# A change to a kernel

A Trainium2 kernel in Tile. Each change is traced through the code before it is run; then its result is given, and at the end why.

## The inputs

From the reference program:

~~~python
D_MODEL = 1024
BATCH = 1
SEQ = 512
DEPTH = 1
DEC_BATCH = 1
DEC_SEQ = 64
PAST_LEN = 1024
CHUNK = 64
Q_BLOCK = 128
FOX_HEADS = 8
FOX_DIM = 64
MLA_HEADS = 8
MLA_NOPE = 64
MLA_ROPE = 32
MLA_VDIM = 64
Q_LORA = 384
KV_LORA = 256
D_FF = 2816
CONV_W = 3
ROPE_THETA = 10000.0
EPS = 1e-6
NEG = -1e30
FOX_W = FOX_HEADS * FOX_DIM
MLA_W = MLA_HEADS * MLA_VDIM
D_MIX = FOX_W + MLA_W
IN_SIZES = [FOX_W, FOX_W, FOX_W, FOX_HEADS, Q_LORA, KV_LORA, MLA_ROPE]
D_IN = sum(IN_SIZES)
IN_SPLIT_POINTS = [int(s) for s in np.cumsum(IN_SIZES)[:-1]]
kernel_name = "fox_mla_hybrid_convffn_stream_step"
_drawn_inputs = setup_inputs
def setup_inputs(seed: int = 0) -> dict:
    key = jax.random.key(seed)
    ks = jax.random.split(key, 32)
    f32 = jnp.float32
    nrm = lambda k, s: jax.random.normal(k, s, f32)
    return {
        "x_prompt": nrm(ks[0], (BATCH, SEQ, D_MODEL)),
        "x_sample": nrm(ks[1], (DEC_BATCH, DEC_SEQ, D_MODEL)),
        "cache_fox_k": nrm(ks[2], (DEPTH, DEC_BATCH, PAST_LEN, FOX_HEADS, FOX_DIM)),
        "cache_fox_v": nrm(ks[3], (DEPTH, DEC_BATCH, PAST_LEN, FOX_HEADS, FOX_DIM)),
        "cache_fox_logf": jax.nn.log_sigmoid(2.0 + 0.5 * nrm(ks[4], (DEPTH, DEC_BATCH, PAST_LEN, FOX_HEADS))),
        "cache_mla_latent": nrm(ks[5], (DEPTH, DEC_BATCH, PAST_LEN, KV_LORA)),
        "cache_mla_krope": nrm(ks[6], (DEPTH, DEC_BATCH, PAST_LEN, MLA_ROPE)),
        "state_ffn_conv": nrm(ks[7], (DEPTH, DEC_BATCH, CONV_W - 1, 2 * D_FF)),
        "attn_norm": 1.0 + 0.05 * nrm(ks[8], (DEPTH, D_MODEL)),
        "w_in": nrm(ks[9], (DEPTH, D_MODEL, D_IN)) * D_MODEL ** -0.5,
        "b_forget": 2.0 + 0.5 * nrm(ks[10], (DEPTH, FOX_HEADS)),
        "q_norm": 1.0 + 0.05 * nrm(ks[11], (DEPTH, Q_LORA)),
        "w_q_up": nrm(ks[12], (DEPTH, Q_LORA, MLA_HEADS * (MLA_NOPE + MLA_ROPE))) * Q_LORA ** -0.5,
        "kv_norm": 1.0 + 0.05 * nrm(ks[13], (DEPTH, KV_LORA)),
        "w_uk": nrm(ks[14], (DEPTH, KV_LORA, MLA_HEADS, MLA_NOPE)) * KV_LORA ** -0.5,
        "w_uv": nrm(ks[15], (DEPTH, KV_LORA, MLA_HEADS, MLA_VDIM)) * KV_LORA ** -0.5,
        "w_out": nrm(ks[16], (DEPTH, D_MIX, D_MODEL)) * D_MIX ** -0.5,
        "ffn_norm": 1.0 + 0.05 * nrm(ks[17], (DEPTH, D_MODEL)),
        "w_up": nrm(ks[18], (DEPTH, D_MODEL, 2 * D_FF)) * D_MODEL ** -0.5,
        "conv_w": nrm(ks[19], (DEPTH, CONV_W, 2 * D_FF)) * CONV_W ** -0.5,
        "conv_b": 0.01 * nrm(ks[20], (DEPTH, 2 * D_FF)),
        "w_down": nrm(ks[21], (DEPTH, D_FF, D_MODEL)) * D_FF ** -0.5,
        "final_norm": 1.0 + 0.05 * nrm(ks[22], (D_MODEL,)),
    }
def setup_inputs(seed=0):
    import zlib
    import numpy as np
    out = dict(_drawn_inputs(seed))
    spreads = {}
    factors = {'cache_fox_logf': 6.426, 'cache_mla_krope': 2.818, 'q_norm': 8.0, 'conv_b': 7.972}
    for name, (base, spread) in spreads.items():
        noise = np.random.default_rng([zlib.crc32(name.encode()), seed]).standard_normal(out[name].shape)
        drawn = base * np.exp(spread * noise) if base else spread * noise
        out[name] = __import__('jax').numpy.asarray(drawn.astype(out[name].dtype))
    for name, factor in factors.items():
        out[name] = (out[name] * factor).astype(out[name].dtype)
    return out
~~~

## The kernel

This version passes the check below.

~~~python
import numpy as np
import concourse.bacc as bacc
import concourse.bass as bass
import concourse.tile as tile
from concourse import mybir
from concourse.bass_utils import run_bass_kernel_spmd
F32 = mybir.dt.float32
F32R = mybir.dt.float32r
BF16 = mybir.dt.bfloat16
PSUM = bass.MemoryType.PSUM
AF = mybir.ActivationFunctionType
ALU = mybir.AluOpType
AX = mybir.AxisListType
P = 128
D, NP, NS = 1024, 512, 64
T = NP + NS
PAST = 1024
KEYS = PAST + NS
FF = 2816
NCH = FF // P
GROUPS = ((0, 8), (8, 15), (15, 22))
EPS = 1e-6
NEG = -1e30
FOX_SCALE = 64 ** -0.5
MLA_SCALE = 96 ** -0.5
SCH = ((0, 384), (384, 384), (768, 320))
C_GA, C_GF, C_GL, C_GQ, C_GKV = 0, 8, 16, 24, 27
C_CW, C_CB, C_ST = 29, 29 + 132, 29 + 176
N_PAR = 29 + 176 + 88
K_ID, K_MF, K_MM, K_M2, K_SEL = 0, 128, 256, 384, 448
N_CON = 448 + 8
MEM = {}
def build(nc, tc, io):
    from contextlib import ExitStack
    es = ExitStack()
    pool = es.enter_context(tc.tile_pool(name="sb", bufs=1))
    psp = es.enter_context(tc.tile_pool(name="ps", bufs=1, space=PSUM))
    V, S, G, PE = nc.vector, nc.scalar, nc.gpsimd, nc.tensor
    def f(ap):
        return ap.bitcast(F32)
    def sb(shape, dt, tag, bufs, name=None):
        n = int(np.prod(shape[1:])) * (2 if dt == BF16 else 4)
        MEM[tag] = max(MEM.get(tag, 0), bufs * ((n + 31) // 32 * 32))
        return pool.tile(shape, dt, tag=tag, bufs=bufs, name=name or tag)
    def raw():
        return sb([P, 580], F32, "raw", 9)
    def mixt():
        return sb([P, T], F32, "mix", 8)
    def xst():
        return sb([P, 2, T], F32R, "xs", 8)
    def small(n=1):
        return sb([P, 4], F32, "small", 24)
    banks = {"g": 3, "s": 2, "t": 2, "o": 1}
    rot = []
    def bank(tag):
        return psp.tile([P, 512], F32, tag=tag, bufs=banks[tag], name=tag)
    def psg():
        if ffn[0]:
            if len(rot) < 2:
                rot.extend("ggsstgto")
            return bank(rot.pop(0)), bank(rot.pop(0))
        return bank("g"), bank("g")
    ffn = [False]
    def pss():
        return bank("s")
    def pst():
        return bank("t")
    def pso():
        return bank("o")
    x_in = []
    for kc in range(8):
        xt = raw()
        (nc.sync if kc % 2 == 0 else nc.scalar).dma_start(xt[:, :T], io["xT"][:, kc, :])
        x_in.append(xt)
    par = sb([P, N_PAR], F32, "par", 1)
    G.dma_start(par, io["par"])
    con = sb([P, 1152], F32, "sp", 1)
    G.dma_start(con[:, :N_CON], io["con"])
    bf = sb([8, 1], F32, "bf", 1)
    G.dma_start(bf, io["b_f"])
    ident = sb([P, P], F32, "ident", 1)
    V.tensor_copy(ident, con[:, K_ID:K_ID + P])
    ones = sb([P, P], F32, "ones", 1)
    V.memset(ones, 1.0)
    bfc = sb([P, 448], BF16, "bfc", 1)
    V.tensor_copy(bfc, con[:, 0:448])
    identb, mfox, mmla, mfs = bfc[:, 0:128], bfc[:, 128:256], bfc[:, 256:384], bfc[:, 384:448]
    sel = sb([40, 8], F32, "sel", 1)
    V.tensor_copy(sel, con[0:40, K_SEL:K_SEL + 8])
    def wload(src, width):
        r = sb([P, 1024], F32, "wr", 2)
        n = src.shape[-1]
        nc.sync.dma_start(r[:, :n], src)
        hl = sb([P, 2, 1024], F32R, "wh", 2)
        S.activation(hl[:, 0, :width], r[:, :width], AF.Copy)
        V.tensor_tensor(hl[:, 1, :width], r[:, :width], f(hl[:, 0, :width]), op=ALU.subtract)
        return hl
    HA = ((0, 288), (288, 288))
    HB = ((0, 256), (256, 320))
    def gemm(ps, M, hl, acts, halves, base=0):
        n = len(acts)
        for kc in range(n):
            for pi, (wi, xi) in enumerate(((0, 1), (0, 0), (1, 0))):
                for hf, (o, w) in enumerate(halves):
                    PE.matmul(ps[hf][:M, :w], lhsT=hl[:, wi, base + kc * M:base + (kc + 1) * M],
                              rhs=acts[kc][:, xi, o:o + w],
                              start=(kc == 0 and pi == 0), stop=(kc == n - 1 and pi == 2))
    def evac(op, dst, ps, r=slice(0, P)):
        for hf, (o, w) in enumerate(HA):
            op(dst[:, o:o + w], ps[hf][r, :w], slice(o, o + w))
    def sumsq(tiles):
        acc = None
        for t in tiles:
            s = raw()[:, :T]
            S.activation(s, t, AF.Square)
            if acc is None:
                acc = s
            else:
                V.tensor_tensor(acc, acc, s, op=ALU.add)
        ps = psg()
        for hf, (o, w) in enumerate(HA):
            PE.matmul(ps[hf][:, :w], lhsT=ones, rhs=acc[:, o:o + w], start=True, stop=True)
        return ps
    def rstd(tiles, n, out):
        ps = sumsq(tiles)
        v = raw()[:, :T]
        evac(lambda d, p, c: V.tensor_scalar(d, p, 1.0 / n, EPS, op0=ALU.mult, op1=ALU.add), v, ps)
        y = raw()[:, :T]
        S.activation(y, v, AF.Ln)
        S.activation(y, y, AF.Exp, scale=-0.5)
        a = raw()[:, :T]
        V.tensor_tensor(a, y, y, op=ALU.mult)
        V.scalar_tensor_tensor(a, a, -0.5, v, op0=ALU.mult, op1=ALU.mult)
        V.scalar_tensor_tensor(out, a, 1.5, y, op0=ALU.add, op1=ALU.mult)
    def split_scaled(dst, src, g):
        S.activation(dst[:, 0], src, AF.Copy, scale=g)
        V.scalar_tensor_tensor(dst[:, 1], src, g, f(dst[:, 0]), op0=ALU.mult, op1=ALU.subtract)
    xhl = []
    for kc in range(8):
        t = xst()
        split_scaled(t, x_in[kc][:, :T], par[:, C_GA + kc:C_GA + kc + 1])
        xhl.append(t)
    R = sb([P, T], F32, "R", 1)
    rstd([t[:, :T] for t in x_in], D, R)
    def in_tile(u, M=P):
        hl = wload(io["w_in"][u], 1024)
        ps = psg()
        gemm(ps, M, hl, xhl, HA)
        return ps
    SWAP = list(range(16, 32)) + list(range(16))
    def rope(dst, src, n):
        cos = raw()[:n, :T]
        nc.sync.dma_start(cos, io["cos"][:n])
        sin = raw()[:n, :T]
        nc.sync.dma_start(sin, io["sin"][:n])
        sw = raw()[:n, :T]
        V.stream_shuffle(sw, src, SWAP)
        G.tensor_tensor(sw, sw, sin, op=ALU.mult)
        V.tensor_tensor(dst, src, cos, op=ALU.mult)
        V.tensor_tensor(dst, dst, sw, op=ALU.add)
    hl = wload(io["w_krf"], 8 * 72)
    ps = psg()
    gemm(ps, 72, hl, xhl, HA)
    krraw = raw()[:32, :T]
    evac(lambda d, p, c: V.tensor_tensor(d, p, R[0:32, c], op=ALU.mult), krraw, ps, slice(0, 32))
    z = raw()[:8, :T]
    evac(lambda d, p, c: V.tensor_tensor(d, p, R[32:40, c], op=ALU.mult), z, ps, slice(32, 40))
    V.tensor_scalar(z, z, bf, None, op0=ALU.add)
    mn = raw()[:8, :T]
    V.scalar_tensor_tensor(mn, z, -1.0, z, op0=ALU.mult, op1=ALU.min)
    e = raw()[:8, :T]
    S.activation(e, mn, AF.Exp)
    up = raw()[:8, :T]
    V.tensor_scalar(up, e, 1.0, None, op0=ALU.add)
    V.tensor_scalar(mn, up, 1.0, None, op0=ALU.subtract)
    V.tensor_tensor(e, e, mn, op=ALU.subtract)
    S.activation(up, up, AF.Ln)
    V.tensor_tensor(up, up, e, op=ALU.add)
    logf = raw()[:8, :T]
    V.scalar_tensor_tensor(logf, z, 0.0, up, op0=ALU.min, op1=ALU.subtract)
    G.dma_start(io["o_logf"], logf)
    zero8 = sb([8, 2 * T], F32, "qr", 1)
    G.memset(zero8, 0.0)
    fp = raw()[:8, :T]
    V.tensor_tensor_scan(fp[:, :NP], logf[:, :NP], zero8[:, :NP], 0.0, op0=ALU.add, op1=ALU.add)
    Fh = sb([8, T], F32R, "mix", 8)
    Fl = sb([8, T], F32R, "mix", 8)
    V.tensor_copy(Fh[:, :NP], fp[:, :NP])
    V.tensor_tensor(Fl[:, :NP], fp[:, :NP], f(Fh[:, :NP]), op=ALU.subtract)
    lc = sb([8, 1152], F32, "sp", 1)
    G.dma_start(lc[:, :PAST], io["logf_c"])
    fs = sb([8, 1152], F32, "spt", 1)
    V.tensor_tensor_scan(fs[:, :PAST], lc[:, :PAST], zero8[:, :PAST], 0.0, op0=ALU.add, op1=ALU.add)
    V.tensor_tensor_scan(fs[:, PAST:KEYS], logf[:, NP:T], zero8[:, :NS], fs[:, PAST - 1:PAST], op0=ALU.add, op1=ALU.add)
    Fs = sb([40, 1152], F32R, "cf", 1)
    G.memset(f(Fs), 0.0)
    V.tensor_copy(Fs[0:8, :KEYS], fs[:, :KEYS])
    V.tensor_tensor(Fs[32:40, :KEYS], fs[:, :KEYS], f(Fs[0:8, :KEYS]), op=ALU.subtract)
    kr = raw()[:32, :T]
    rope(kr, krraw, 32)
    G.dma_start(io["o_kr"], kr)
    KR = sb([96, NP], F32R, "KR", 1)
    S.activation(KR[0:32], kr[:, :NP], AF.Copy)
    V.tensor_tensor(KR[32:64], kr[:, :NP], f(KR[0:32]), op=ALU.subtract)
    S.activation(KR[64:96], kr[:, :NP], AF.Copy)
    krs = sb([32, NS], F32, "krs", 1)
    G.tensor_copy(krs, kr[:, NP:T])
    def softmax_tail(rows, p, nm, W, src):
        sm = small()
        S.activation(p, src, AF.Exp, bias=nm, accum_out=sm[:, 0:1])
        V.reciprocal(sm[:, 1:2], sm[:, 0:1])
        G.tensor_scalar(p, p, sm[:, 1:2], 1.0, op0=ALU.mult, op1=ALU.mult)
    def head_tile():
        return sb([P, 4, T], F32R, "A", 2)
    def make_v(vraw):
        t = pst()
        for j in range(4):
            PE.transpose(t[:, j * P:(j + 1) * P], vraw[:, j * P:(j + 1) * P], ident)
        vt = sb([P, 8, 2, 64], F32R, "v", 2)
        tv = t.rearrange("p (a d) -> p a d", d=64)
        S.activation(vt[:, :, 0, :], tv, AF.Copy)
        V.tensor_tensor(vt[:, :, 1, :], tv, f(vt[:, :, 0, :]), op=ALU.subtract)
        return vt
    PTO = (0, 1024, 1792, 2304)
    def attend(score, mask, vt, hh, mix):
        ps_ = []
        for i in range(4):
            W = P * (i + 1)
            N = max(256, W)
            s = pss()
            score(i, s, N)
            PE.matmul(s[:, P * i:W], lhsT=identb, rhs=mask, start=False, stop=True)
            nm = small()
            V.reduce_max(nm[:, 0:1], s[:, :W], axis=AX.X, negate=True)
            p = sb([P, W], F32, f"p{i}", 1)
            softmax_tail(P, p, nm[:, 0:1], W, s[:, :W])
            ps_.append(p)
        pt = sb([P, 2816], F32R, "B", 2)
        pts = []
        for j in range(4):
            w = P * (4 - j)
            t = pst()
            for i in range(j, 4):
                PE.transpose(t[:, P * (i - j):P * (i - j + 1)], ps_[i][:, P * j:P * (j + 1)], ident)
            full = max(256, w)
            ptj = pt[:, PTO[j]:PTO[j] + 2 * full].rearrange("p (a b) -> p a b", a=2)
            off = full - w
            if off:
                G.memset(f(ptj[:, :, 0:off]), 0.0)
            S.activation(ptj[:, 0, off:], t[:, :w], AF.Copy)
            V.tensor_tensor(ptj[:, 1, off:], t[:, :w], f(ptj[:, 0, off:]), op=ALU.subtract)
            pts.append(ptj)
        o = pso()
        for j in range(4):
            q0 = min(P * j, 256)
            for a in range(2):
                PE.matmul(o[:, q0:], lhsT=vt[:, 2 * j + hh].rearrange("p a d -> p (a d)"), rhs=pts[j][:, a, :],
                          start=(j == 0 and a == 0), stop=(j == 3 and a == 1))
        lo = sb([64, NP], F32, "lo", 1)
        S.activation(lo, o[64:128], AF.Copy)
        V.tensor_tensor(mix[64 * hh:64 * hh + 64, :NP], o[0:64], lo, op=ALU.add)
    def block_diag(qraw):
        qb = sb([P, P], F32, "qb", 1)
        G.memset(qb, 0.0)
        V.tensor_copy(qb[0:64, 0:64], qraw[0:64, NP:T])
        V.tensor_copy(qb[64:128, 64:128], qraw[64:128, NP:T])
        return qb
    def sample_softmax(score):
        sp = sb([P, 1152], F32, "sp", 1)
        mx = small()
        for c, (o, w) in enumerate(SCH):
            s = pss()
            score(c, s, o, w)
            V.tensor_scalar(sp[:, o:o + w], s[:, :w], 1.0, None, op0=ALU.mult, op1=ALU.max, accum_out=mx[:, c:c + 1])
        nm = small()
        V.reduce_max(nm[:, 0:1], mx[:, 0:3], axis=AX.X, negate=True)
        softmax_tail(P, sp[:, :KEYS], nm[:, 0:1], KEYS, sp[:, :KEYS])
        spt = sb([P, 9, P], F32, "spt", 1)
        for g in range(3):
            t = pst()
            n = 4 if g < 2 else 1
            for j in range(n):
                b = 4 * g + j
                w = min(P, KEYS - P * b)
                PE.transpose(t[:w, P * j:P * (j + 1)], sp[:, P * b:P * b + w], ident)
            if g < 2:
                V.tensor_copy(spt[:, 4 * g:4 * g + 4, :], t.rearrange("p (a b) -> p a b", a=4))
            else:
                V.tensor_copy(spt[0:64, 8, :], t[0:64, 0:P])
        return spt
    def pv_sample(out, v, spt):
        for j in range(9):
            k = min(P, KEYS - P * j)
            PE.matmul(out, lhsT=v[:k, j, :], rhs=spt[:k, j, :], start=(j == 0), stop=(j == 8))
    def diag_out(mix, o):
        S.activation(mix[0:64, NP:T], o[0:64, 0:64], AF.Copy)
        S.activation(mix[64:128, NP:T], o[64:128, 64:128], AF.Copy)
    def copy_p(dst, src):
        G.tensor_scalar(dst, f(src), 1.0, 1.0, op0=ALU.mult, op1=ALU.mult)
    mixes = []
    def fox_gemm(p):
        ps = in_tile(p)
        k = raw()
        evac(lambda d, p, c: V.tensor_tensor(d, p, R[:, c], op=ALU.mult), k, ps)
        G.dma_start(io["o_k"][p], k[:, :T])
        ps = in_tile(4 + p)
        q = raw()
        evac(lambda d, p, c: V.scalar_tensor_tensor(d, p, FOX_SCALE, R[:, c], op0=ALU.mult, op1=ALU.mult), q, ps)
        ps = in_tile(8 + p)
        v = raw()
        evac(lambda d, p, c: V.tensor_tensor(d, p, R[:, c], op=ALU.mult), v, ps)
        G.dma_start(io["o_v"][p], v[:, :T])
        return q, k, v
    def q_stack(st, qraw, hh):
        r = slice(64 * hh, 64 * hh + 64)
        o = slice(64 - 64 * hh, 128 - 64 * hh)
        S.activation(st[r, 0, :NP], qraw[r, :NP], AF.Copy)
        V.tensor_tensor(st[o, 0, :NP], qraw[r, :NP], f(st[r, 0, :NP]), op=ALU.subtract)
        return r, o
    def fox_pair(p, q, k, v):
        vt = make_v(v)
        mix = mixt()
        mixes.append(mix)
        for hh in range(2):
            h = 2 * p + hh
            st = head_tile()
            r, o = q_stack(st, q, hh)
            copy_p(st[0:64, 1, :NP], st[r, 0, :NP])
            G.memset(f(st[64:66, 1, :NP]), -1.0)
            S.activation(st[r, 2, :NP], k[r, :NP], AF.Copy)
            copy_p(st[o, 2, :NP], st[r, 2, :NP])
            V.tensor_tensor(st[0:64, 3, :NP], k[r, :NP], f(st[r, 2, :NP]), op=ALU.subtract)
            nc.sync.dma_start(f(st[64:65, 3, :NP]), f(Fh[h:h + 1, :NP]))
            nc.sync.dma_start(f(st[65:66, 3, :NP]), f(Fl[h:h + 1, :NP]))
            def score(i, s, N, st=st):
                c = slice(P * i, P * (i + 1))
                PE.matmul(s[:, :N], lhsT=st[:, 0, c], rhs=st[:, 2, :N], start=True, stop=False)
                PE.matmul(s[:, :N], lhsT=st[0:66, 1, c], rhs=st[0:66, 3, :N], start=False, stop=False)
            attend(score, mfox, vt, hh, mix)
        sk = sb([P, 1152], F32, "sk", 2)
        nc.sync.dma_start(sk[:, :PAST], io["k_c"][p])
        V.tensor_copy(sk[:, PAST:KEYS], k[:, NP:T])
        sv = sb([P, 9, P], F32, "sv", 2)
        nc.sync.dma_start(sv[:, 0:8, :], io["v_c"][p])
        t = pst()
        PE.transpose(t[:64, :P], v[:, NP:T], ident)
        V.tensor_copy(sv[0:64, 8, :], t[0:64, :P])
        qb = block_diag(q)
        sl = sb([40, P], F32R, "sl", 1)
        for hh in range(2):
            V.tensor_copy(sl[:, 64 * hh:64 * hh + 64], sel[:, 2 * p + hh:2 * p + hh + 1].to_broadcast([40, 64]))
        def score(c, s, o, w):
            PE.matmul(s[:, :w], lhsT=qb, rhs=sk[:, o:o + w], start=True, stop=False)
            PE.matmul(s[:, :w], lhsT=sl, rhs=Fs[0:40, o:o + w], start=False, stop=(c < 2))
            if c == 2:
                PE.matmul(s[:, 256:320], lhsT=identb, rhs=mfs, start=False, stop=True)
        spt = sample_softmax(score)
        o = pso()
        pv_sample(o[:, :P], sv, spt)
        diag_out(mix, o)
    for p in range(4):
        fox_pair(p, *fox_gemm(p))
    Rc = raw()[:, :T]
    craw = []
    for a in range(2):
        ps = in_tile(12 + a)
        c = raw()[:, :T]
        evac(lambda d, p, c: V.tensor_tensor(d, p, R[:, c], op=ALU.mult), c, ps)
        craw.append(c)
    rstd(craw, 256, Rc)
    chl = []
    ctok = [sb([P, 9, P], F32, "sv", 2) for _ in range(2)]
    cT = [sb([P, 1152], F32, "sk", 2) for _ in range(2)]
    for a in range(2):
        g = par[:, C_GKV + a:C_GKV + a + 1]
        V.scalar_tensor_tensor(craw[a], craw[a], g, Rc, op0=ALU.mult, op1=ALU.mult)
        G.dma_start(io["o_lat"][a], craw[a])
        t = xst()
        S.activation(t[:, 0], craw[a], AF.Copy)
        V.tensor_tensor(t[:, 1], craw[a], f(t[:, 0]), op=ALU.subtract)
        chl.append(t)
        nc.sync.dma_start(cT[a][:, :PAST], io["c_T"][:, a, :])
        V.tensor_copy(cT[a][:, PAST:KEYS], craw[a][:, NP:T])
        nc.sync.dma_start(ctok[a][:, 0:8, :], io["c_tok"][:, a])
        tp = pst()
        PE.transpose(tp[:64, :P], craw[a][:, NP:T], ident)
        V.tensor_copy(ctok[a][0:64, 8, :], tp[0:64, :P])
    krc = sb([32, 1152], F32, "spt", 1)
    nc.sync.dma_start(krc[:, :PAST], io["kr_T"])
    V.tensor_copy(krc[:, PAST:KEYS], krs)
    KS = sb([96, 1152], F32R, "cf", 1)
    S.activation(KS[0:32, :KEYS], krc[:, :KEYS], AF.Copy)
    V.tensor_tensor(KS[32:64, :KEYS], krc[:, :KEYS], f(KS[0:32, :KEYS]), op=ALU.subtract)
    S.activation(KS[64:96, :KEYS], krc[:, :KEYS], AF.Copy)
    qcr = []
    for a in range(3):
        ps = in_tile(14 + a)
        c = raw()[:, :T]
        evac(lambda d, p, c: V.tensor_tensor(d, p, R[:, c], op=ALU.mult), c, ps)
        qcr.append(c)
    Rq = raw()[:, :T]
    rstd(qcr, 384, Rq)
    qhl = []
    for a in range(3):
        V.scalar_tensor_tensor(qcr[a], qcr[a], par[:, C_GQ + a:C_GQ + a + 1], Rq, op0=ALU.mult, op1=ALU.mult)
        t = xst()
        S.activation(t[:, 0], qcr[a], AF.Copy)
        V.tensor_tensor(t[:, 1], qcr[a], f(t[:, 0]), op=ALU.subtract)
        qhl.append(t)
    def q_up(u):
        hl = wload(io["w_qu"][u], 384)
        ps = psg()
        gemm(ps, P, hl, qhl, HA)
        q = raw()[:, :T]
        evac(lambda d, p, c: S.activation(d, p, AF.Copy, scale=MLA_SCALE), q, ps)
        return q
    def mla_pair(p, q, qrh, qrl):
        wm = sb([P, 512], F32, "wm", 2)
        nc.sync.dma_start(wm, io["w_m"][p][:, 256:768])
        hl = wload(io["w_m"][p][:, 0:512], 512)
        ps = psg()
        for b in range(2):
            n = 0
            for kc in range(2):
                for wi, xi in ((0, 1), (0, 0), (1, 0)):
                    PE.matmul(ps[b], lhsT=hl[:, wi, b * 256 + kc * P:b * 256 + (kc + 1) * P],
                              rhs=chl[kc][:, xi, :NP], start=(n == 0), stop=(n == 5))
                    n += 1
        v = raw()[:, :NP]
        S.activation(v, ps[1], AF.Copy)
        vt = make_v(v)
        mix = mixt()
        mixes.append(mix)
        qs = sb([96, P], F32R, "qs", 2)
        for hh in range(2):
            st = head_tile()
            r, o = q_stack(st, q, hh)
            S.activation(st[r, 2, :NP], ps[0][r, :], AF.Copy)
            copy_p(st[o, 2, :NP], st[r, 2, :NP])
            V.tensor_tensor(st[r, 3, :NP], ps[0][r, :], f(st[r, 2, :NP]), op=ALU.subtract)
            b = 32 * (2 * (p % 2) + hh)
            for d, src in ((0, qrh), (32, qrh), (64, qrl)):
                V.tensor_copy(st[d:d + 32, 1, :], f(src[b:b + 32, :]))
            V.tensor_copy(qs[:, 64 * hh:64 * hh + 64], f(st[0:96, 1, NP:T]))
            def score(i, s, N, st=st, r=r):
                c = slice(P * i, P * (i + 1))
                PE.matmul(s[:, :N], lhsT=st[:, 0, c], rhs=st[:, 2, :N], start=True, stop=False)
                PE.matmul(s[:, :N], lhsT=st[r, 0, c], rhs=st[r, 3, :N], start=False, stop=False)
                PE.matmul(s[:, :N], lhsT=st[0:96, 1, c], rhs=KR[0:96, :N], start=False, stop=False)
            attend(score, mmla, vt, hh, mix)
        qb = block_diag(q)
        ps = pso()
        for a in range(2):
            PE.matmul(ps[:, a * P:(a + 1) * P], lhsT=wm[:, 256 + a * P:256 + (a + 1) * P], rhs=qb, start=True, stop=True)
        ql = sb([P, 2, P], F32, "ql", 2)
        V.tensor_copy(ql, ps[:, 0:256].rearrange("p (a b) -> p a b", a=2))
        def score(c, s, o, w):
            for a in range(2):
                PE.matmul(s[:, :w], lhsT=ql[:, a, :], rhs=cT[a][:, o:o + w], start=(a == 0), stop=False)
            PE.matmul(s[:, :w], lhsT=qs, rhs=KS[0:96, o:o + w], start=False, stop=True)
        spt = sample_softmax(score)
        ps = pso()
        for a in range(2):
            pv_sample(ps[:, a * P:(a + 1) * P], ctok[a], spt)
        ol = sb([P, 2, P], F32, "ql", 2)
        V.tensor_copy(ol, ps[:, 0:256].rearrange("p (a b) -> p a b", a=2))
        ps = pso()
        for a in range(2):
            PE.matmul(ps[:, :P], lhsT=wm[:, a * P:(a + 1) * P], rhs=ol[:, a, :], start=(a == 0), stop=(a == 1))
        diag_out(mix, ps)
    for half in range(2):
        qr = q_up(4 + half)
        qrr = raw()[:, :T]
        rope(qrr, qr, P)
        qrt = sb([P, 2, T], F32R, "qr", 1)
        qrh, qrl = qrt[:, 0], qrt[:, 1]
        S.activation(qrh, qrr, AF.Copy)
        V.tensor_tensor(qrl, qrr, f(qrh), op=ALU.subtract)
        for pp in range(2):
            p = 2 * half + pp
            mla_pair(p, q_up(p), qrh, qrl)
    mhl = []
    for a in range(8):
        t = xst()
        S.activation(t[:, 0], mixes[a], AF.Copy)
        V.tensor_tensor(t[:, 1], mixes[a], f(t[:, 0]), op=ALU.subtract)
        mhl.append(t)
    x2 = []
    for m in range(8):
        hl = wload(io["w_out"][m], 1024)
        xm = mixt()
        nc.sync.dma_start(xm, io["xT"][:, m, :])
        ps = psg()
        gemm(ps, P, hl, mhl, HA)
        evac(lambda d, p, c: V.tensor_tensor(d, p, d, op=ALU.add), xm, ps)
        x2.append(xm)
    ffn[0] = True
    x2hl = []
    for kc in range(8):
        t = xst()
        split_scaled(t, x2[kc], par[:, C_GF + kc:C_GF + kc + 1])
        x2hl.append(t)
    R2 = sb([P, T], F32, "R", 1)
    rstd(x2, D, R2)
    cs = sb([P, 44, 4], F32, "cs", 1)
    def up_conv(ch):
        hl = wload(io["w_up"][ch], 1024)
        ps = psg()
        gemm(ps, P, hl, x2hl, HB)
        u = raw()
        G.memset(u[:, 0:2], 0.0)
        G.tensor_copy(u[:, 514:516], par[:, C_ST + 2 * ch:C_ST + 2 * ch + 2])
        V.tensor_tensor(u[:, 2:258], ps[0][:, :256], R2[:, 0:256], op=ALU.mult)
        V.tensor_tensor(u[:, 258:514], ps[1][:, :256], R2[:, 256:512], op=ALU.mult)
        V.tensor_tensor(u[:, 516:580], ps[1][:, 256:320], R2[:, 512:576], op=ALU.mult)
        G.tensor_copy(cs[:, ch, 0:2], u[:, 512:514])
        G.tensor_copy(cs[:, ch, 2:4], u[:, 578:580])
        t = raw()[:, :578]
        S.activation(t, u[:, 2:580], AF.Identity, bias=par[:, C_CB + ch:C_CB + ch + 1], scale=par[:, C_CW + 88 + ch:C_CW + 88 + ch + 1])
        V.scalar_tensor_tensor(t, u[:, 1:579], par[:, C_CW + 44 + ch:C_CW + 44 + ch + 1], t, op0=ALU.mult, op1=ALU.add)
        V.scalar_tensor_tensor(t, u[:, 0:578], par[:, C_CW + ch:C_CW + ch + 1], t, op0=ALU.mult, op1=ALU.add)
        return t
    gslots = [("A", 2, 2), ("B", 2, 2), ("A", 2, 2), ("B", 2, 2), ("sk", 2, 1), ("sk", 2, 1), ("sv", 2, 1), ("sv", 2, 1), ("cf", 1, 1), ("sp", 1, 1), ("spt", 1, 1)]
    gq = []
    def g_tile():
        if not gq:
            for tag, bufs, n in gslots:
                gq.append((tag, bufs, n))
        tag, bufs, n = gq[0]
        if n == 2:
            w = {"A": 4 * T, "B": 2816}[tag]
            t = sb([P, w], F32R, tag, bufs)
            gq[0] = (t, None, 1)
            return t[:, :2 * T].rearrange("p (a b) -> p a b", a=2)
        gq.pop(0)
        if bufs is None:
            return tag[:, 2 * T:4 * T].rearrange("p (a b) -> p a b", a=2) if tag.shape[-1] >= 4 * T else None
        t = sb([P, 1152], F32R, tag, bufs)
        return t.rearrange("p (a b) -> p a b", a=2)
    for gi, (c0, c1) in enumerate(GROUPS):
        gt = []
        for c in range(c0, c1):
            ga = up_conv(c)
            va = up_conv(NCH + c)
            S.activation(ga, ga, AF.Silu)
            pr = raw()[:, :T]
            V.tensor_tensor(pr[:, 0:512], ga[:, 0:512], va[:, 0:512], op=ALU.mult)
            V.tensor_tensor(pr[:, 512:576], ga[:, 514:578], va[:, 514:578], op=ALU.mult)
            t = g_tile()
            S.activation(t[:, 0], pr, AF.Copy)
            V.tensor_tensor(t[:, 1], pr, f(t[:, 0]), op=ALU.subtract)
            gt.append(t)
        for m in range(8):
            hl = wload(io[f"w_dn{gi}"][m], (c1 - c0) * P)
            ps = psg()
            gemm(ps, P, hl, gt, HA)
            evac(lambda d, p, c: V.tensor_tensor(d, p, d, op=ALU.add), x2[m], ps)
    G.dma_start(io["o_conv"], cs)
    R3 = raw()[:, :T]
    rstd(x2, D, R3)
    for m in range(8):
        V.scalar_tensor_tensor(x2[m], x2[m], par[:, C_GL + m:C_GL + m + 1], R3, op0=ALU.mult, op1=ALU.mult)
        (nc.sync if m % 2 else nc.scalar).dma_start(io["o_y"][m], x2[m])
    es.close()
OUTS = {
    "o_y": (8, P, T), "o_k": (4, P, T), "o_v": (4, P, T), "o_logf": (8, T), "o_lat": (2, P, T),
    "o_kr": (32, T), "o_conv": (P, 44, 4),
}
def _constants():
    i = np.arange(P)
    con = np.zeros((P, N_CON), np.float32)
    con[:, K_ID:K_ID + P] = np.eye(P, dtype=np.float32)
    con[:, K_MF:K_MF + P] = np.where(i[None, :] > i[:, None], NEG, 0.0)
    con[:, K_MM:K_MM + P] = np.where(i[None, :] // 64 > i[:, None] // 64, NEG, 0.0)
    j = np.arange(64)
    con[:, K_M2:K_M2 + 64] = np.where(j[None, :] > (i % 64)[:, None], NEG, 0.0)
    for p in range(4):
        for hh in range(2):
            for r in (0, 32):
                con[r + 2 * p + hh, K_SEL + 2 * p + hh] = -1.0
    pos = np.concatenate([np.arange(NP), PAST + np.arange(NS)]).astype(np.float32)
    half = 16
    inv = np.float32(10000.0) ** (-np.arange(half, dtype=np.float32) / np.float32(half))
    ang = (pos[None, :] * inv[:, None]).astype(np.float32)
    c, s = np.cos(ang).astype(np.float32), np.sin(ang).astype(np.float32)
    cos = np.tile(np.concatenate([c, c], 0), (4, 1))
    sin = np.tile(np.concatenate([-s, s], 0), (4, 1))
    return con, np.ascontiguousarray(cos), np.ascontiguousarray(sin)
def _mtile(w, M=P):
    k, n = w.shape
    return np.ascontiguousarray(w.reshape(k // P, P, n // M, M).transpose(2, 1, 0, 3).reshape(n // M, P, (k // P) * M))
def _layout(i):
    i = {k: np.asarray(v) for k, v in i.items()}
    a = {}
    def cols(v):
        return v.reshape(-1, P).T
    x = np.concatenate([i["x_prompt"][0], i["x_sample"][0]], 0)
    a["xT"] = x.T.reshape(8, P, T).transpose(1, 0, 2)
    a["par"] = np.concatenate([
        cols(i["attn_norm"][0]), cols(i["ffn_norm"][0]), cols(i["final_norm"]), cols(i["q_norm"][0]), cols(i["kv_norm"][0]),
        cols(i["conv_w"][0].reshape(-1)), cols(i["conv_b"][0]),
        i["state_ffn_conv"][0, 0].T.reshape(44, P, 2).transpose(1, 0, 2).reshape(P, 88)], 1)
    a["b_f"] = i["b_forget"].reshape(8, 1)
    a["con"], a["cos"], a["sin"] = _constants()
    w = i["w_in"][0]
    q, k, v, fl, qc, c, kr = np.split(w, np.cumsum([512, 512, 512, 8, 384, 256]), axis=1)
    a["w_in"] = np.concatenate([_mtile(t) for t in (k, q, v, c, qc)], 0)
    a["w_krf"] = _mtile(np.concatenate([kr, fl, np.zeros((D, 32), np.float32)], 1), 72)[0]
    qu = i["w_q_up"][0].reshape(384, 8, 96)
    a["w_qu"] = np.concatenate([_mtile(qu[:, :, :64].reshape(384, 512)), _mtile(qu[:, :, 64:].reshape(384, 256))], 0)
    uk, uv = i["w_uk"][0].reshape(256, 512), i["w_uv"][0].reshape(256, 512)
    a["w_m"] = np.concatenate([_mtile(uk), _mtile(uv), uk.T.reshape(4, P, 256)], 2)
    a["w_out"] = _mtile(i["w_out"][0])
    a["w_up"] = _mtile(i["w_up"][0])
    for gi, (c0, c1) in enumerate(GROUPS):
        a[f"w_dn{gi}"] = _mtile(i["w_down"][0][c0 * P:c1 * P])
    a["k_c"] = i["cache_fox_k"][0, 0].reshape(PAST, 4, P).transpose(1, 2, 0)
    a["v_c"] = i["cache_fox_v"][0, 0].reshape(8, P, 4, P).transpose(2, 1, 0, 3)
    a["logf_c"] = i["cache_fox_logf"][0, 0].T
    cl = i["cache_mla_latent"][0, 0]
    a["c_T"] = cl.T.reshape(2, P, PAST).transpose(1, 0, 2)
    a["c_tok"] = cl.reshape(8, P, 2, P).transpose(1, 2, 0, 3)
    a["kr_T"] = i["cache_mla_krope"][0, 0].T
    return {k: np.ascontiguousarray(v) for k, v in a.items()}
def kernel(**inputs):
    arrays = _layout(inputs)
    nc = bacc.Bacc("TRN2", target_bir_lowering=False, num_devices=1)
    io = {k: nc.dram_tensor(k, v.shape, mybir.dt.from_np(v.dtype), kind="ExternalInput").ap() for k, v in arrays.items()}
    for k, s in OUTS.items():
        io[k] = nc.dram_tensor(k, s, F32, kind="ExternalOutput").ap()
    with tile.TileContext(nc) as tc:
        build(nc, tc, io)
    r = run_bass_kernel_spmd(nc, [arrays], core_ids=[0]).results[0]
    y = r["o_y"].reshape(D, T).T
    k = r["o_k"].reshape(512, T).T
    v = r["o_v"].reshape(512, T).T
    lf = r["o_logf"].T
    lat = r["o_lat"].reshape(256, T).T
    kr = r["o_kr"].T
    cv = r["o_conv"].transpose(2, 1, 0).reshape(4, 2 * FF)
    out = [y[:NP][None], y[NP:][None]]
    for s, n, cc in ((slice(0, NP), NP, cv[0:2]), (slice(NP, T), NS, cv[2:4])):
        out += [k[s].reshape(1, 1, n, 8, 64), v[s].reshape(1, 1, n, 8, 64), lf[s].reshape(1, 1, n, 8),
                lat[s].reshape(1, 1, n, 256), kr[s].reshape(1, 1, n, 32), cc.reshape(1, 1, 2, 2 * FF)]
    return tuple(np.ascontiguousarray(o) for o in out)
~~~

## The check

Each version is built for the chip and then run in the instruction-level simulator with its race detector on. The run must end, and the outputs must be finite and agree with the reference within bounds. A version can fail by a data race, a semaphore race, a deadlock, NaN or inf, wrong values, a read of memory that it has not written, or a refusal by the build. The simulator fills memory that was never written with NaN and refuses most reads of bytes that still belong to an earlier tile. Tile gives a tile its slot at its first write; tiles of one tag take their slots in the order in which the code first writes them, while other ready work may be reordered; a deadlock over slots is found when the kernel is built.

## Change 1, to the kernel above

~~~diff
--- before.py
+++ after.py
@@ -30,6 +30,7 @@
 K_ID, K_MF, K_MM, K_M2, K_SEL = 0, 128, 256, 384, 448
 N_CON = 448 + 8
 MEM = {}
+PB = 2
 def build(nc, tc, io):
     from contextlib import ExitStack
     es = ExitStack()
@@ -43,7 +44,7 @@
         MEM[tag] = max(MEM.get(tag, 0), bufs * ((n + 31) // 32 * 32))
         return pool.tile(shape, dt, tag=tag, bufs=bufs, name=name or tag)
     def raw():
-        return sb([P, 580], F32, "raw", 9)
+        return sb([P, 580], F32, "raw", 8)
     def mixt():
         return sb([P, T], F32, "mix", 8)
     def xst():
@@ -211,7 +212,7 @@
         V.reciprocal(sm[:, 1:2], sm[:, 0:1])
         G.tensor_scalar(p, p, sm[:, 1:2], 1.0, op0=ALU.mult, op1=ALU.mult)
     def head_tile():
-        return sb([P, 4, T], F32R, "A", 2)
+        return sb([P, 4, NP], F32R, "A", 2)
     def make_v(vraw):
         t = pst()
         for j in range(4):
@@ -232,7 +233,7 @@
             PE.matmul(s[:, P * i:W], lhsT=identb, rhs=mask, start=False, stop=True)
             nm = small()
             V.reduce_max(nm[:, 0:1], s[:, :W], axis=AX.X, negate=True)
-            p = sb([P, W], F32, f"p{i}", 1)
+            p = sb([P, W], F32, f"p{i}", PB)
             softmax_tail(P, p, nm[:, 0:1], W, s[:, :W])
             ps_.append(p)
         pt = sb([P, 2816], F32R, "B", 2)
@@ -355,7 +356,7 @@
             if c == 2:
                 PE.matmul(s[:, 256:320], lhsT=identb, rhs=mfs, start=False, stop=True)
         spt = sample_softmax(score)
-        o = pso()
+        o = bank("g")
         pv_sample(o[:, :P], sv, spt)
         diag_out(mix, o)
     for p in range(4):
@@ -440,8 +441,8 @@
             V.tensor_tensor(st[r, 3, :NP], ps[0][r, :], f(st[r, 2, :NP]), op=ALU.subtract)
             b = 32 * (2 * (p % 2) + hh)
             for d, src in ((0, qrh), (32, qrh), (64, qrl)):
-                V.tensor_copy(st[d:d + 32, 1, :], f(src[b:b + 32, :]))
-            V.tensor_copy(qs[:, 64 * hh:64 * hh + 64], f(st[0:96, 1, NP:T]))
+                V.tensor_copy(st[d:d + 32, 1, :], f(src[b:b + 32, :NP]))
+                G.tensor_copy(qs[d:d + 32, 64 * hh:64 * hh + 64], f(src[b:b + 32, NP:T]))
             def score(i, s, N, st=st, r=r):
                 c = slice(P * i, P * (i + 1))
                 PE.matmul(s[:, :N], lhsT=st[:, 0, c], rhs=st[:, 2, :N], start=True, stop=False)
@@ -449,7 +450,7 @@
                 PE.matmul(s[:, :N], lhsT=st[0:96, 1, c], rhs=KR[0:96, :N], start=False, stop=False)
             attend(score, mmla, vt, hh, mix)
         qb = block_diag(q)
-        ps = pso()
+        ps = bank("g")
         for a in range(2):
             PE.matmul(ps[:, a * P:(a + 1) * P], lhsT=wm[:, 256 + a * P:256 + (a + 1) * P], rhs=qb, start=True, stop=True)
         ql = sb([P, 2, P], F32, "ql", 2)
@@ -459,12 +460,12 @@
                 PE.matmul(s[:, :w], lhsT=ql[:, a, :], rhs=cT[a][:, o:o + w], start=(a == 0), stop=False)
             PE.matmul(s[:, :w], lhsT=qs, rhs=KS[0:96, o:o + w], start=False, stop=True)
         spt = sample_softmax(score)
-        ps = pso()
+        ps = bank("g")
         for a in range(2):
             pv_sample(ps[:, a * P:(a + 1) * P], ctok[a], spt)
         ol = sb([P, 2, P], F32, "ql", 2)
         V.tensor_copy(ol, ps[:, 0:256].rearrange("p (a b) -> p a b", a=2))
-        ps = pso()
+        ps = bank("g")
         for a in range(2):
             PE.matmul(ps[:, :P], lhsT=wm[:, a * P:(a + 1) * P], rhs=ol[:, a, :], start=(a == 0), stop=(a == 1))
         diag_out(mix, ps)
@@ -520,7 +521,7 @@
         V.scalar_tensor_tensor(t, u[:, 1:579], par[:, C_CW + 44 + ch:C_CW + 44 + ch + 1], t, op0=ALU.mult, op1=ALU.add)
         V.scalar_tensor_tensor(t, u[:, 0:578], par[:, C_CW + ch:C_CW + ch + 1], t, op0=ALU.mult, op1=ALU.add)
         return t
-    gslots = [("A", 2, 2), ("B", 2, 2), ("A", 2, 2), ("B", 2, 2), ("sk", 2, 1), ("sk", 2, 1), ("sv", 2, 1), ("sv", 2, 1), ("cf", 1, 1), ("sp", 1, 1), ("spt", 1, 1)]
+    gslots = [("A", 2, 1), ("B", 2, 2), ("A", 2, 1), ("B", 2, 2), ("sk", 2, 1), ("sk", 2, 1), ("sv", 2, 1), ("sv", 2, 1), ("cf", 1, 1), ("sp", 1, 1), ("spt", 1, 1)]
     gq = []
     def g_tile():
         if not gq:
@@ -535,7 +536,7 @@
         gq.pop(0)
         if bufs is None:
             return tag[:, 2 * T:4 * T].rearrange("p (a b) -> p a b", a=2) if tag.shape[-1] >= 4 * T else None
-        t = sb([P, 1152], F32R, tag, bufs)
+        t = sb([P, 2048 if tag == "A" else 1152], F32R, tag, bufs)[:, :1152]
         return t.rearrange("p (a b) -> p a b", a=2)
     for gi, (c0, c1) in enumerate(GROUPS):
         gt = []
~~~

### Trace

1. The diff, hunk by hunk.
 - `PB = 2` is added as a constant.
 - `raw()` goes from 9 to 8 slots of tag "raw" (2320 bytes each).
 - `head_tile()` shrinks from `[P, 4, T]` to `[P, 4, NP]`, tag "A", 2 slots.
 - The `p{i}` tiles in `attend` go from 1 to 2 slots each.
 - In `fox_pair`, the sample output moves from `pso()` to `bank("g")`.
 - In `mla_pair`, `st[d:d + 32, 1, :]` now reads `src[b:b + 32, :NP]`, and `qs` is written by three GpSimd copies straight from `src[b:b + 32, NP:T]`.
 - In `mla_pair`, three more `pso()` calls become `bank("g")`.
 - `gslots` marks "A" as holding one FFN tile, and `g_tile` allocates width 2048 for "A", sliced to 1152.

2. Space first, since the total may be near the limit. The changed tags are raw 8×2320 = 18560, A 2×8192 = 16384, and p0 to p3 2×(512+1024+1536+2048) = 10240. The others are mix 18432, xs 36864, small 768, par 1184, sp 4608, bf 32, ident 512, ones 512, bfc 896, sel 32, wr 8192, wh 16384, R 2304, qr 4608, spt 4608, cf 4608, KR 2048, krs 256, v 8192, B 22528, lo 2048, qb 512, sk 9216, sv 9216, sl 512, wm 4096, qs 1024, ql 2048, cs 704. The sum is 212128 bytes. The Trainium skill's SBUF page gives about 208 KiB usable per partition on trn2. There are about 700 bytes left. The change costs a net 752 bytes, so the passing version stood at 211376. It fits.

3. The "raw" tag, first trips. The kernel's first allocations are `xt = raw()` for kc = 0 to 7, each first written by a DMA. Tiles of a tag are first written in code order, so these eight take slots 0 to 7 of the eight that now exist. The ninth raw tile in code order has to be found, along with the question of which of the eight can be freed before it is written.

4. Readers of `x_in[kc]`: `split_scaled(t, x_in[kc][:, :T], ...)` reads each into an "xs" tile, and that needs no raw slot. The next reader is `rstd([t[:, :T] for t in x_in], D, R)`, whose `sumsq` runs `s = raw()[:, :T]` and then `S.activation(s, t, AF.Square)`. No other raw tile is requested between the loads and this line: `par`, `con`, `bf`, `ident`, `ones`, `bfc`, `sel` and `xst()` all use other tags.

5. First trip of `sumsq` with 8 slots. The ninth raw tile is the first `s`, written by Square of `x_in[0]`. For this write a slot must be free, so one of `x_in[0]` to `x_in[7]` must be released, and a tile is released only after all of its accessors.
 - `x_in[0]`: its last reader is this same Square, which cannot start without the slot.
 - `x_in[1]` to `x_in[7]`: each still has its own Square to come, and each of those writes a later raw tile (tenth to sixteenth), which is first written after the ninth.
 So no tile among the eight can be released before the ninth is written.

6. The count is set against the old number. With 9 slots the first `s` (which becomes `acc`) took slot 8. Square of `x_in[0]` then finished and freed slot 0, which the second `s` took. Square of `x_in[1]` freed slot 1 for the third, and so on to the eighth. The ninth slot was exactly what started the chain. Could scheduling order save the 8-slot version, for example by delaying the load of `x_in[7]`? Its DMA is the eighth first write of the tag, and the order within a tag holds, so `s` cannot go ahead of it. The cycle stands: Square of `x_in[0]` needs a slot, and the slot needs Square of `x_in[0]`.

7. The remaining places, briefly. `head_tile` at width 512: `q_stack`, the `copy_p` calls and the Fh and Fl DMAs use `:NP`, and the score slices reach `P * (i + 1)` = 512 at i = 3 and `:N` at most 512. The only reader of columns 512 to 575 was the old `qs` copy, which is gone.

8. The new `qs` copies: for d = 0, 32, 64 and hh = 0, 1 they fill rows 0 to 95 and columns 0 to 127, every element the score matmul `lhsT=qs` reads. The sources `qrh` and `qrl` were written over all T columns by `S.activation(qrh, qrr, AF.Copy)` and the subtraction. All operands are in SBUF, which GpSimd may access. Reading partition b and writing partition d crosses partitions just as `copy_p(st[o, 2, :NP], ...)` does, and the producers are ScalarE and VectorE instructions for which Tile emits the waits.

9. The "g" banks: 3+2+2+1 = 8 in total, unchanged. In `mla_pair`, `psg()` holds two banks until the second head's reads of `ps[0]`, which come before `block_diag`. The later single "g" tiles are each evacuated by `V.tensor_copy(ql, ...)`, `V.tensor_copy(ol, ...)` or `diag_out`, so three slots rotate. No wait goes back on itself here.

10. `g_tile`: one cycle now gives A 1, B 2, A 1, B 2, sk 2, sv 2, cf, sp, spt = 13 tiles. Group 0 takes 8 (A, B, B, A, B, B, sk, sk), group 1 takes the other 5 and then A and a B half, and group 2 takes the other B half, A, B, B, sk, sk, sv. Reused slots belong to an earlier group whose matmuls come first in code, B's halves included. The slice `[:, :1152]` rearranges to 2×576. This closes.

11. Doubling `p{i}` only loosens the "p" slots.

12. Weighing: one fault is found, and it lies in the kernel's opening section, before any compute result can matter. It follows from slot counts alone and holds on every schedule. The forecast is a deadlock over the eight "raw" slots at the first Square in `sumsq`, found when the kernel is built.

Verdict before the run: it deadlocks (chance of passing: 2 in 100).

### Result

The version deadlocked.

~~~text
DeadlockException: Deadlock detected!
Tile sl_1068 (needed by I-1069, InstTensorCopy from kernel.py::352) is waiting for a slot of tag 'sl' (without tag= or offset=, a tile's tag is its name) of pool 'sb' (bufs=1); all of that tag's slots are held by sl_639.
Tile qb_1064 (needed by I-1065, InstMemset from kernel.py::265) is waiting for a slot of tag 'qb' (without tag= or offset=, a tile's tag is its name) of pool 'sb' (bufs=1); all of that tag's slots are held by qb_635.
Tile raw_116 (needed by I-117, InstActivation from kernel.py::116) is waiting for a slot of tag 'raw' (without tag= or offset=, a tile's tag is its name) of pool 'sb' (bufs=8); all of that tag's slots are held by raw_61, raw_63, raw_65, raw_67, raw_69, raw_71, raw_73, raw_75.
Tile sk_1485 (needed by I-1486, InstDMACopy from kernel.py::342) is waiting for a slot of tag 'sk' (without tag= or offset=, a tile's tag is its name) of pool 'sb' (bufs=2); all of that tag's slots are held by sk_1056, sk_627.
Tile sv_1488 (needed by I-1489, InstDMACopy from kernel.py::345) is waiting for a slot of tag 'sv' (without tag= or offset=, a tile's tag is its name) of pool 'sb' (bufs=2); all of that tag's slots are held by sv_1059, sv_630.
Tile wh_323 (needed by I-324, InstActivation from kernel.py::96) is waiting for a slot of tag 'wh' (without tag= or offset=, a tile's tag is its name) of pool 'sb' (bufs=2); all of that tag's slots are held by wh_155, wh_264.
Tile wr_691 (needed by I-692, InstDMACopy from kernel.py::94) is waiting for a slot of tag 'wr' (without tag= or offset=, a tile's tag is its name) of pool 'sb' (bufs=2); all of that tag's slots are held by wr_321, wr_379.
Tile wm_3120 (needed by I-3121, InstDMACopy from kernel.py::420) is waiting for a slot of tag 'wm' (without tag= or offset=, a tile's tag is its name) of pool 'sb' (bufs=2); all of that tag's slots are held by wm_2425, wm_2752.
[cut]
~~~

## Trying a fix

Step 5 of the trace found this fault: raw_116 is the first Square's output `s`, and raw_61 to raw_75 are the eight `x_in` tiles. That output needs space outside "raw"; tag "qr" is unoccupied in code order at every `rstd` call. The message is cut.

~~~diff
--- before.py
+++ after.py
@@ -113,5 +113,5 @@
         acc = None
         for t in tiles:
-            s = raw()[:, :T]
+            s = raw()[:, :T] if acc is not None else sb([P, 2 * T], F32, "qr", 1)[:, :T]
             S.activation(s, t, AF.Square)
             if acc is None:
~~~

The first Square writes into "qr" and frees `x_in[0]` for the second, so the chain starts with eight raw slots. The tile has the 4608 bytes already held for `zero8` and `qrt`, so space does not grow. In code order "qr" is never needed twice at once, and later raw use stays within eight. A smaller risk is something hidden in the GpSimd copies to `qs` or the "g" banks. Chance of passing: 90 in 100.

The patched version passed the check.

The run confirms that the build finds no slot deadlock and that the outputs pass in the simulator; the patched version was not run on a chip. The patch cures the fault and keeps all of change 1, including eight raw slots. It gives up a little freedom: the first writes of `zero8` and `qrt` now also wait for an earlier `acc` in "qr" to be released. No hunk was tested alone.

## Why change 1 failed

The rule, from the check's notes on slots and from Tile's release of a tile after all its accessors: an instruction that is the last reader of one tile and the first writer of another of the same tag needs a slot beyond those held. Before the change the ninth slot supplied it. The other waits shown in the message are likely downstream, since their holders' remaining uses come after this `rstd` in the code.

On a chip. The build stops while the instructions are being ordered, so no program exists and nothing reaches a chip.

The trace in hindsight. The forecast was right. Step 5 decided it, and step 6 confirms it against nine slots.

Step 9 is false in one detail. The two banks of `psg()` are separate tiles, and the last reader of `ps[1]` in `mla_pair` is `S.activation(v, ps[1], AF.Copy)`, so only `ps[0]` is held until the second head's reads. Its conclusion stands.

Step 2 is false in its figures. `sb` rounds each tile up to a multiple of 32 bytes, as the step does for "par", so a "raw" slot counts 2336 bytes and not 2320. The sum is then 212256 bytes with about 600 left, the net cost is 736, and the version before stood at 211520. Its conclusion that the change fits stands. The patched version adds no space and keeps every edit of change 1, so its pass bears out the conclusions of steps 7 to 11 in the simulator for the whole, not for each hunk alone.

To carry over. When a change lowers a tag's slot count, look at every first write of a tile of that tag. Unless a slot is free, it must come from an earlier tile whose remaining accessors do not wait, directly or through other waits such as the order of the tag's first writes, for that write. An instruction that reads one tile and first writes another of the tag cannot take the slot of the tile it reads.
